# A change to a kernel

A Trainium2 kernel in Tile. Each change is traced through the code before it is run; then its result is given, and at the end why.

## The inputs

From the reference program:

~~~python
D_MODEL = 2048
BATCH = 1
SEQ = 1024
DEPTH = 1
DEC_BATCH = 8
DEC_SEQ = 8
PAST_LEN = 8192
PAGE_SIZE = 128
MIX = D_MODEL
W_A = MIX // 2
H_A = 16
HD_A = W_A // H_A
CONV_A = 4
C_LRU = 8.0
W_B = MIX // 4
CONV_B = 31
W_C = MIX // 4
H_C = 8
HD_C = W_C // H_C
CHUNK = 128
EPS = 1e-6
SPLITS = (W_A, W_A, W_B, W_B, W_B, W_C, W_C, W_C)
IN_COLS = sum(SPLITS)
kernel_name = "hybrid_lru_conformer_gmlp_decoder_step"
_first_inputs = setup_inputs
_narrow_inputs = setup_inputs
~~~

The reference program's inputs, by name, type and shape:

~~~text
x_prompt: float32 [1, 1024, 2048]
x_sample: float32 [8, 8, 2048]
c_prompt: float32 [1, 2048]
c_sample: float32 [8, 2048]
state_lru_conv: float32 [1, 8, 3, 1024]
state_lru_h: float32 [1, 8, 1024]
state_ccm_conv: float32 [1, 8, 30, 512]
norm_g: float32 [1, 2048]
w_ada: float32 [1, 2048, 6144]
b_ada: float32 [1, 6144]
w_in: float32 [1, 2048, 5120]
conv_a_w: float32 [1, 4, 1024]
conv_a_b: float32 [1, 1024]
lru_wa: float32 [1, 16, 64, 64]
lru_ba: float32 [1, 1024]
lru_wi: float32 [1, 16, 64, 64]
lru_bi: float32 [1, 1024]
lru_lam: float32 [1, 1024]
conv_b_w: float32 [1, 31, 512]
conv_b_b: float32 [1, 512]
ln_b_g: float32 [1, 512]
ln_b_b: float32 [1, 512]
ln_c_g: float32 [1, 512]
ln_c_b: float32 [1, 512]
gmlp_ws: float32 [1, 8, 128, 128]
gmlp_bs: float32 [1, 8, 128]
w_out: float32 [1, 2048, 2048]
final_g: float32 [2048]
~~~

## The kernel

This version passes the check below.

~~~python
from contextlib import ExitStack
import concourse.bass as bass
import concourse.tile as tile
from concourse import mybir
from concourse.masks import make_identity
from concourse._compat import with_exitstack
F32 = mybir.dt.float32
F32R = mybir.dt.float32r
AF = mybir.ActivationFunctionType
ALU = mybir.AluOpType
PSUM = bass.MemoryType.PSUM
P = 128
KT = 16
EPS = 1e-6
T0 = 512
NS = 64
T1 = T0 + NS
TM = T1
VEC = {}
_off = 0
for _n, _w in (("norm_g", 16), ("b_ada", 48), ("caw", 32), ("cab", 8), ("lba", 8), ("lbi", 8),
               ("lam", 8), ("cbw", 124), ("cbb", 4), ("lbg", 4), ("lbb", 4), ("lcg", 4),
               ("lcb", 4), ("fg", 16), ("h0", 64), ("sxa", 192), ("sglu", 960)):
    VEC[_n] = (_off, _w)
    _off += _w
NV = _off
XA, GA, GLA, GLB, GB, UU, VV, GC = 0, 8, 16, 20, 24, 28, 32, 36
IN_GROUP = [VV, VV + 1, VV + 2, VV + 3, GLB, GLA]
IN_SINGLE = ([GLB + 1, GLA + 1, GC, GC + 1, UU, UU + 1, UU + 2, UU + 3, GC + 2, GC + 3]
             + [GLB + 2, GLA + 2, XA, XA + 1, GA, GLB + 3, GLA + 3, XA + 2, GA + 1, XA + 3, GA + 2,
                XA + 4, GA + 3, XA + 5, GA + 4, GB, XA + 6, GA + 5, GB + 1, XA + 7, GA + 6, GB + 2,
                GB + 3, GA + 7])
OUT_K = [12, 13, 14, 15, 0, 1, 2, 3, 4, 8, 5, 9, 6, 10, 11, 7]
N_GRP = 6
N_OUT1 = 10
@with_exitstack
def decoder_layer(ctx: ExitStack, tc: tile.TileContext, a):
    nc = tc.nc
    cpool = ctx.enter_context(tc.tile_pool(name="cpool", bufs=1))
    xp = ctx.enter_context(tc.tile_pool(name="xp", bufs=17))
    mp = ctx.enter_context(tc.tile_pool(name="mp", bufs=16))
    sp_ = ctx.enter_context(tc.tile_pool(name="sp", bufs=4))
    wp = ctx.enter_context(tc.tile_pool(name="wp", bufs=2))
    stp = ctx.enter_context(tc.tile_pool(name="stp", bufs=2))
    pmm = ctx.enter_context(tc.tile_pool(name="pmm", bufs=3, space=PSUM))
    pmi = ctx.enter_context(tc.tile_pool(name="pmi", bufs=2, space=PSUM))
    HP = 4000
    def mi(name):
        return pmi.tile([P, 512], F32, tag="mi", name=name)
    vec = cpool.tile([P, NV], F32, name="vec")
    cT = cpool.tile([P, KT, 9], F32, name="cT")
    nc.sync.dma_start(cT, a["cT"])
    def vs(n, i=None, w=1):
        o, k = VEC[n]
        if i is None:
            return vec[:, o:o + k]
        return vec[:, o + i * w:o + (i + 1) * w]
    ident = cpool.tile([P, P], F32, name="ident")
    make_identity(nc, ident)
    sel = cpool.tile([P, 9], F32, name="sel")
    nc.vector.tensor_tensor(sel[0:18, :], ident[0:18, 0:9], ident[0:18, 9:18], op=ALU.add)
    one_d = cpool.tile([P, P], F32, name="one_d")
    nc.gpsimd.memset(one_d, 1.0 / 2048.0)
    one_c = cpool.tile([P, P], F32, name="one_c")
    nc.gpsimd.memset(one_c, 1.0 / 512.0)
    adam = cpool.tile([P, 48, 9], F32, name="adam")
    bs = cpool.tile([P, 4, P], F32, name="bs")
    sp8 = cpool.tile([P, 8], F32, name="sp8")
    nsp8 = cpool.tile([P, 8], F32, name="nsp8")
    car_xa = cpool.tile([P, 8, 3], F32, name="car_xa")
    car_h = cpool.tile([P, 8], F32, name="car_h")
    car_glu = cpool.tile([P, 4, 30], F32, name="car_glu")
    hs_out = cpool.tile([P, 8, 8], F32, name="hs_out")
    cs = cpool.tile([P, KT * 18 + 110], F32R, name="cs")
    nc.gpsimd.memset(car_xa, 0.0)
    nc.gpsimd.memset(car_h, 0.0)
    nc.gpsimd.memset(car_glu, 0.0)
    def split(raw, hi, lo):
        nc.scalar.copy(hi, raw)
        nc.vector.tensor_tensor(lo, raw, hi.bitcast(F32), op=ALU.subtract)
    def load_w(src, n):
        with tc.high_priority(HP):
            raw = wp.tile([P, 1024], F32, tag="wr", name="w_raw", bufs=3)
            nc.sync.dma_start(raw[:, :n], src)
            hi = wp.tile([P, 1024], F32R, tag="wh", name="w_hi")
            lo = wp.tile([P, 1024], F32R, tag="wl", name="w_lo")
            split(raw[:, :n], hi[:, :n], lo[:, :n])
        return hi, lo
    def small_w(src, rows, mask):
        raw = wp.tile([P, 256], F32, tag="sr", name="s_raw")
        n = src.shape[-1]
        nc.sync.dma_start(raw[0:rows, :n], src)
        if mask:
            v3 = raw[0:rows, :n].rearrange("p (a b) -> p a b", a=2)
            nc.gpsimd.affine_select(v3, v3, pattern=[[0, 2], [1, n // 2]], compare_op=ALU.is_ge,
                                    fill=0.0, base=0, channel_multiplier=-1)
        hi = wp.tile([P, 256], F32R, tag="sh", name="s_hi")
        lo = wp.tile([P, 256], F32R, tag="sl", name="s_lo")
        split(raw[0:rows, :n], hi[0:rows, :n], lo[0:rows, :n])
        return hi, lo
    def mm3(out, wh, wl, xh, xl, start, stop):
        nc.tensor.matmul(out, wh, xh, start=start, stop=False)
        nc.tensor.matmul(out, wh, xl, start=False, stop=False)
        nc.tensor.matmul(out, wl, xh, start=False, stop=stop)
    sg = cpool.tile([P, KT, 9], F32, name="sg")
    nc.scalar.activation(sg, cT, AF.Sigmoid)
    nc.vector.tensor_tensor(sg, sg, cT, op=ALU.mult)
    nc.gpsimd.memset(cs[:, KT * 18:].bitcast(F32), 0.0)
    cs3 = cs[:, :KT * 18].rearrange("p (k n) -> p k n", n=18)
    nc.scalar.copy(cs3[:, :, 0:9], sg)
    nc.vector.tensor_tensor(cs3[:, :, 9:18], sg, cs3[:, :, 0:9].bitcast(F32), op=ALU.subtract)
    def ada_chunk(n):
        ps = pmm.tile([P, 2, 512], F32, tag="mm", name="ps_ada")[:, 0, :]
        for b in range(8):
            hi, lo = load_w(a["w_ada"][n, b], 1024)
            for j in range(2):
                k = 2 * b + j
                st = cs[:, k * 18:k * 18 + P]
                nc.tensor.matmul(ps, st, hi[:, j * 512:(j + 1) * 512], start=(k == 0), stop=False)
                nc.tensor.matmul(ps, st, lo[:, j * 512:(j + 1) * 512], start=False, stop=(k == 15))
        ada_fin(n, ps)
    def ada_fin(n, ps):
        with tc.high_priority(HP):
            rows = sp_.tile([P, 512], F32, tag="xr", name="rows")
            nc.scalar.copy(rows[0:18, :], ps[0:18, :])
            pt = mi("ps_adat")
            for j in range(4):
                nc.tensor.matmul(pt[:, j * 9:(j + 1) * 9], rows[0:18, j * P:(j + 1) * P],
                                 sel[0:18, :], start=True, stop=True)
            dst = adam[:, n * 4:n * 4 + 4, :]
            o = VEC["b_ada"][0] + n * 4
            nc.vector.tensor_tensor(dst, pt[:, 0:36].rearrange("p (a b) -> p a b", b=9),
                                    vec[:, o:o + 4].unsqueeze(2).to_broadcast([P, 4, 9]), op=ALU.add)
            if 4 <= n < 8:
                o = VEC["norm_g"][0] + (n - 4) * 4
                nc.vector.scalar_tensor_tensor(
                    dst, dst, 1.0, vec[:, o:o + 4].unsqueeze(2).to_broadcast([P, 4, 9]),
                    op0=ALU.add, op1=ALU.mult)
    def halves(T):
        return [(0, 512)] if T == T0 else [(0, 288), (288, 576)]
    def rstd_of(src, T, ones, pool, tag):
        nch = T // P + (1 if T % P else 0)
        R = pool.tile([P, TM], F32, tag=tag, name="rstd", bufs=1 if tag == "R0" else None)
        pv = mi("ps_var")
        w = min(T, T0) // P
        for c in range(nch):
            n = min(P, T - c * P)
            nc.tensor.matmul(pv[0:n, c:c + 1], src[:, c * P:c * P + n], ones[:, 0:1], start=True, stop=True)
        st = stp.tile([P, 4, 8], F32, tag="st", name="st")
        v, r, q = st[:, 0, 0:nch], st[:, 1, 0:nch], st[:, 2, 0:nch]
        groups = [(P, 0, w)] + ([(T - T0, w, nch)] if nch > w else [])
        for (p, u, e) in groups:
            v, r, q = st[0:p, 0, u:e], st[0:p, 1, u:e], st[0:p, 2, u:e]
            nc.vector.tensor_scalar(v, pv[0:p, u:e], EPS, None, op0=ALU.add)
            nc.scalar.activation(q, v, AF.Sqrt)
            nc.vector.reciprocal(r, q)
            nc.vector.tensor_tensor(q, r, r, op=ALU.mult)
            nc.vector.tensor_tensor(q, q, v, op=ALU.mult)
            nc.vector.tensor_scalar(q, q, -0.5, 1.5, op0=ALU.mult, op1=ALU.add)
            nc.vector.tensor_tensor(r, r, q, op=ALU.mult)
        for (u, e) in ((0, T0), (T0, T)):
            if u == e:
                continue
            pb = mi("ps_bc")
            for c in range(u // P, (e + P - 1) // P):
                n = min(P, e - c * P)
                o = c * P - u
                nc.tensor.matmul(pb[:, o:o + n], st[0:n, 1, c:c + 1].to_broadcast([n, P]), ident[0:n, 0:n],
                                 start=True, stop=True)
            nc.scalar.copy(R[:, u:e], pb[:, 0:e - u])
        return R
    def norm_x(k, x, R, T):
        sh, sc = adam[:, k, :], adam[:, 16 + k, :]
        hi = xp.tile([P, TM], F32R, tag="xh", name="xn_hi")
        lo = xp.tile([P, TM], F32R, tag="xl", name="xn_lo")
        nc.vector.scalar_tensor_tensor(x[:, :T0], x[:, :T0], sc[:, 0:1], R[:, :T0], op0=ALU.mult, op1=ALU.mult)
        nc.scalar.activation(hi[:, :T0], x[:, :T0], AF.Identity, bias=sh[:, 0:1])
        nc.vector.scalar_tensor_tensor(lo[:, :T0], x[:, :T0], sh[:, 0:1], hi[:, :T0].bitcast(F32),
                                       op0=ALU.add, op1=ALU.subtract)
        if T > T0:
            s3 = x[:, T0:T1].rearrange("p (b l) -> p b l", l=8)
            nc.vector.tensor_tensor(x[:, T0:T1], x[:, T0:T1], R[:, T0:T1], op=ALU.mult)
            nc.vector.tensor_tensor(s3, s3, sc[:, 1:9].unsqueeze(2).to_broadcast([P, 8, 8]), op=ALU.mult)
            nc.vector.tensor_tensor(s3, s3, sh[:, 1:9].unsqueeze(2).to_broadcast([P, 8, 8]), op=ALU.add)
            nc.scalar.copy(hi[:, T0:T1], x[:, T0:T1])
            nc.vector.tensor_tensor(lo[:, T0:T1], x[:, T0:T1], hi[:, T0:T1].bitcast(F32), op=ALU.subtract)
        return hi, lo
    def pview(ps, j, T):
        return ps[:, j, :] if T == T0 else ps[:, :, :288]
    def sview(t, T):
        return t[:, :T0] if T == T0 else t[:, :T1].rearrange("p (a b) -> p a b", a=2)
    def mm_unit(ps, j, wh, wl, xh, xl, T, start, stop):
        if T == T0:
            mm3(ps[:, j, :], wh, wl, xh[:, :T0], xl[:, :T0], start, stop)
        else:
            for (h, (u, v)) in enumerate(halves(T)):
                mm3(ps[:, h, :v - u], wh, wl, xh[:, u:v], xl[:, u:v], start, stop)
    R_next = {}
    def stats_x1(tp):
        acc = tp.tile([P, TM], F32, tag="t", name="acc_x")
        for k in range(KT):
            x = sp_.tile([P, TM], F32, tag="xr", name="x_s")
            nc.sync.dma_start(x[:, :T1], a["x1"][k])
            if k == 0:
                nc.scalar.activation(acc[:, :T1], x[:, :T1], AF.Square)
            else:
                nc.scalar.activation(x[:, :T1], x[:, :T1], AF.Square)
                nc.vector.tensor_tensor(acc[:, :T1], acc[:, :T1], x[:, :T1], op=ALU.add)
        R_next["R"] = rstd_of(acc, T1, one_d, tp, "t")
    class Part:
        pass
    def run_mix(tp, part, T):
        samp = T > T0
        mx = {}
        pads = {}
        sigs = {}
        def mxt(k):
            if k not in mx:
                mx[k] = mp.tile([P, TM], F32, tag="mx", name=f"mx{k}")
            return mx[k]
        def tt(name, dt=F32):
            return tp.tile([P, TM], dt, tag="t", name=name)
        def layernorm(vsrc):
            s = tt("ln_s")
            nc.vector.tensor_tensor(s[:, :T], vsrc[0][:, :T], vsrc[1][:, :T], op=ALU.add)
            nc.vector.tensor_tensor(s[:, :T], s[:, :T], vsrc[2][:, :T], op=ALU.add)
            nc.vector.tensor_tensor(s[:, :T], s[:, :T], vsrc[3][:, :T], op=ALU.add)
            for (u, v) in halves(T):
                ps = mi("ps_mean")
                nc.tensor.matmul(ps[:, :v - u], one_c, s[:, u:v], start=True, stop=True)
                for i in range(4):
                    nc.vector.tensor_tensor(vsrc[i][:, u:v], vsrc[i][:, u:v], ps[:, :v - u], op=ALU.subtract)
            s2 = tt("ln_s2")
            nc.scalar.activation(s2[:, :T], vsrc[0][:, :T], AF.Square)
            for i in range(1, 4):
                q = tt("ln_q")
                nc.scalar.activation(q[:, :T], vsrc[i][:, :T], AF.Square)
                nc.vector.tensor_tensor(s2[:, :T], s2[:, :T], q[:, :T], op=ALU.add)
            rs = rstd_of(s2, T, one_c, tp, "t")
            for i in range(4):
                nc.vector.tensor_tensor(vsrc[i][:, :T], vsrc[i][:, :T], rs[:, :T], op=ALU.mult)
        def group_c():
            vt = [mxt(12 + i) for i in range(4)]
            layernorm(vt)
            for i in range(4):
                v = vt[i]
                nc.scalar.activation(v[:, :T], v[:, :T], AF.Identity, scale=vs("lcg", i), bias=vs("lcb", i))
                if samp:
                    nc.sync.dma_start(a["o_vn"][i], v[:, T0:T1])
                wh, wl = small_w(a["ws"][i], P, True)
                th = tt("tok_h", F32R)
                tl = tt("tok_l", F32R)
                pt = mi("ps_tr")
                for c in range(4):
                    nc.tensor.transpose(pt[:, c * P:(c + 1) * P], v[:, c * P:(c + 1) * P], ident)
                nc.scalar.copy(th[:, :T0], pt)
                nc.vector.tensor_tensor(tl[:, :T0], pt, th[:, :T0].bitcast(F32), op=ALU.subtract)
                if samp:
                    uh, ul = small_w(a["wss"][i], NS, True)
                    sh = tp.tile([P, P], F32R, tag="tsh", name="ts_h", bufs=1)
                    sl = tp.tile([P, P], F32R, tag="tsl", name="ts_l", bufs=1)
                    p2 = mi("ps_trs")
                    nc.tensor.transpose(p2[0:NS, 0:P], v[:, T0:T1], ident)
                    nc.scalar.copy(sh[0:NS, :], p2[0:NS, 0:P])
                    nc.vector.tensor_tensor(sl[0:NS, :], p2[0:NS, 0:P], sh[0:NS, :].bitcast(F32), op=ALU.subtract)
                for cc in range(2):
                    pm = mi("ps_mix")
                    for c in range(2):
                        q = 2 * cc + c
                        mm3(pm[:, c * 256:(c + 1) * 256], th[:, q * P:(q + 1) * P], tl[:, q * P:(q + 1) * P],
                            wh, wl, True, True)
                    for h in range(2):
                        r = slice(h * 64, (h + 1) * 64)
                        src = pm.rearrange("p (c x t) -> p c x t", c=2, x=2)[r, :, h, :]
                        dst = v[r, cc * 256:(cc + 1) * 256].rearrange("p (c t) -> p c t", c=2)
                        nc.vector.tensor_tensor(dst, src, bs[r, i:i + 1, :].to_broadcast([64, 2, P]), op=ALU.add)
                if samp:
                    p3 = mi("ps_mixs")
                    mm3(p3[:, 0:P], sh[0:NS, :], sl[0:NS, :], uh[0:NS, 0:P], ul[0:NS, 0:P], True, True)
                    for h in range(2):
                        r = slice(h * 64, (h + 1) * 64)
                        src = p3[r, h * 64:(h + 1) * 64].rearrange("p (b t) -> p b t", t=8)
                        dst = v[r, T0:T1].rearrange("p (b t) -> p b t", t=8)
                        nc.vector.tensor_tensor(dst, src, bs[r, i:i + 1, 0:8].to_broadcast([64, 8, 8]), op=ALU.add)
        def put_pad(pad, H, write):
            write(pad[:, H:H + T0] if not samp else None)
        def conv(pad, H, out, wname, bname, i):
            W = H + 1
            w = vs(wname, i, W)
            b = vs(bname, i)
            nc.vector.tensor_scalar(out[:, :T0], pad[:, 0:T0], w[:, 0:1], b, op0=ALU.mult, op1=ALU.add)
            for j in range(1, W):
                nc.vector.scalar_tensor_tensor(out[:, :T0], pad[:, j:j + T0], w[:, j:j + 1], out[:, :T0],
                                               op0=ALU.mult, op1=ALU.add)
            if samp:
                ps3 = pad[:, H + T0:].rearrange("p (b l) -> p b l", b=8)
                o3 = out[:, T0:T1].rearrange("p (b l) -> p b l", b=8)
                nc.vector.tensor_scalar(o3, ps3[:, :, 0:8], w[:, 0:1], b, op0=ALU.mult, op1=ALU.add)
                for j in range(1, W):
                    nc.vector.scalar_tensor_tensor(o3, ps3[:, :, j:j + 8], w[:, j:j + 1], o3,
                                                   op0=ALU.mult, op1=ALU.add)
        def pieces(ps, j, pad, H):
            if not samp:
                return [(ps[:, j, :], pad[:, H:H + T0], 0, T0)]
            p3 = pad[:, H + T0:].rearrange("p (b l) -> p b l", b=8)
            return [(ps[:, 0, 0:288], pad[:, H:H + 288], 0, 288),
                    (ps[:, 1, 0:224], pad[:, H + 288:H + T0], 288, T0),
                    (ps[:, 1, 224:288].rearrange("p (b l) -> p b l", b=8), p3[:, :, H:], T0, T1)]
        def hist(pad, H, car, state):
            nc.gpsimd.tensor_copy(pad[:, 0:H], car)
            if samp:
                p3 = pad[:, H + T0:].rearrange("p (b l) -> p b l", b=8)
                nc.gpsimd.tensor_copy(p3[:, :, 0:H], state.rearrange("p (b l) -> p b l", b=8))
        def new_hist(pad, H, car, state):
            nc.gpsimd.tensor_copy(car, pad[:, T0:T0 + H])
            if samp:
                p3 = pad[:, H + T0:].rearrange("p (b l) -> p b l", b=8)
                nc.gpsimd.tensor_copy(state.rearrange("p (b l) -> p b l", b=8), p3[:, :, 8:8 + H])
        def glu(i, ps, j):
            H = 30
            pad = tp.tile([P, H + T0 + 8 * (H + 8)], F32, tag="pb", name="pad_b", bufs=2)
            state = vs("sglu", i, 240)
            hist(pad, H, car_glu[:, i, :], state)
            with tc.high_priority(HP // 2):
                s = sigs.pop(i)
                for (src, dst, u, v) in pieces(ps, j, pad, H):
                    sv = s[:, u:v] if len(src.shape) == 2 else s[:, u:v].rearrange("p (b l) -> p b l", b=8)
                    nc.vector.tensor_tensor(dst, src, sv, op=ALU.mult)
            new_hist(pad, H, car_glu[:, i, :], state)
            with tc.high_priority(-300):
                conv(pad, H, mxt(8 + i), "cbw", "cbb", i)
            def ln_b():
                bt = [mxt(8 + q) for q in range(4)]
                layernorm(bt)
                for q in range(4):
                    z = bt[q]
                    s = tt("lb_s")
                    nc.scalar.activation(s[:, :T], z[:, :T], AF.Sigmoid, scale=vs("lbg", q), bias=vs("lbb", q))
                    nc.vector.tensor_scalar(z[:, :T], z[:, :T], vs("lbg", q), vs("lbb", q), op0=ALU.mult, op1=ALU.add)
                    nc.vector.tensor_tensor(z[:, :T], z[:, :T], s[:, :T], op=ALU.mult)
            if i == 3:
                defer(3, ln_b)
        def lru(i, ps, j):
            H = 3
            pad = tp.tile([P, H + T0 + 8 * (H + 8)], F32, tag="pa", name="pad_a", bufs=2)
            state = vs("sxa", i, 24)
            hist(pad, H, car_xa[:, i, :], state)
            with tc.high_priority(HP // 2):
                for (src, dst, u, v) in pieces(ps, j, pad, H):
                    nc.scalar.copy(dst, src)
            new_hist(pad, H, car_xa[:, i, :], state)
            xc = tt("xac")
            conv(pad, H, xc, "caw", "cab", i)
            xh = tt("xac_h", F32R)
            xl = tt("xac_l", F32R)
            split(xc[:, :T], xh[:, :T], xl[:, :T])
            wh, wl = small_w(a["lruw"][i], P, False)
            defer(1, lambda: lru2(i, xc, xh, xl, wh, wl))
        def lru2(i, xc, xh, xl, wh, wl):
            r = tt("gate_r")
            ig = tt("gate_i")
            for (g, dst, bn) in ((0, r, "lba"), (1, ig, "lbi")):
                for (u, v) in halves(T):
                    pg = mi("ps_gate")
                    mm3(pg[:, :v - u], wh[:, g * P:(g + 1) * P], wl[:, g * P:(g + 1) * P],
                        xh[:, u:v], xl[:, u:v], True, True)
                    nc.scalar.activation(dst[:, u:v], pg[:, :v - u], AF.Sigmoid, bias=vs(bn, i))
            th = tt("tanh")
            nc.scalar.activation(th[:, :T], r[:, :T], AF.Tanh, scale=sp8[:, i:i + 1])
            nc.scalar.activation(r[:, :T], r[:, :T], AF.Exp, scale=nsp8[:, i:i + 1])
            nc.vector.tensor_tensor(ig[:, :T], ig[:, :T], xc[:, :T], op=ALU.mult)
            nc.scalar.activation(xc[:, :T], r[:, :T], AF.Square)
            nc.vector.scalar_tensor_tensor(th[:, :T], xc[:, :T], 1.0, th[:, :T], op0=ALU.add, op1=ALU.mult)
            nc.scalar.activation(th[:, :T], th[:, :T], AF.Sqrt)
            nc.vector.tensor_tensor(ig[:, :T], ig[:, :T], th[:, :T], op=ALU.mult)
            h = mxt(i)
            nc.vector.tensor_tensor_scan(h[:, :T0], r[:, :T0], ig[:, :T0], car_h[:, i:i + 1],
                                         op0=ALU.mult, op1=ALU.add)
            nc.gpsimd.tensor_copy(car_h[:, i:i + 1], h[:, T0 - 1:T0])
            if samp:
                a0 = r[:, T0:T1].rearrange("p (b l) -> p b l", b=8)[:, :, 0]
                b0 = ig[:, T0:T1].rearrange("p (b l) -> p b l", b=8)[:, :, 0]
                tmp = tp.tile([P, 8], F32, tag="tmp8", name="tmp8", bufs=2)
                nc.vector.tensor_tensor(tmp, a0, vs("h0", i, 8), op=ALU.mult)
                nc.vector.tensor_tensor(b0, b0, tmp, op=ALU.add)
                nc.vector.memset(a0, 0.0)
                nc.vector.tensor_tensor_scan(h[:, T0:T1], r[:, T0:T1], ig[:, T0:T1], 0.0,
                                             op0=ALU.mult, op1=ALU.add)
                nc.gpsimd.tensor_copy(hs_out[:, i, :], h[:, T0:T1].rearrange("p (b l) -> p b l", b=8)[:, :, 7])
        def gated(k, pv):
            with tc.high_priority(HP // 2):
                s = tt("gsig")
                nc.scalar.activation(sview(s, T), pv, AF.Sigmoid)
                nc.vector.tensor_tensor(sview(s, T), pv, sview(s, T), op=ALU.mult)
            m = mxt(k)
            nc.vector.tensor_tensor(m[:, :T], m[:, :T], s[:, :T], op=ALU.mult)
        def finish(ct, ps, j):
            pv = pview(ps, j, T)
            if ct >= GC:
                gated(12 + ct - GC, pv)
            elif ct >= VV:
                with tc.high_priority(HP // 2):
                    nc.scalar.copy(sview(mxt(12 + ct - VV), T), pv)
                if ct == VV + 3:
                    group_c()
            elif ct >= UU:
                with tc.high_priority(HP // 2):
                    u = tt("u")
                    nc.scalar.copy(sview(u, T), pv)
                m = mxt(12 + ct - UU)
                nc.vector.tensor_tensor(m[:, :T], m[:, :T], u[:, :T], op=ALU.mult)
            elif ct >= GB:
                gated(8 + ct - GB, pv)
            elif ct >= GLB:
                with tc.high_priority(HP // 2):
                    s = tt("glu_s")
                    nc.scalar.activation(sview(s, T), pv, AF.Sigmoid)
                sigs[ct - GLB] = s
            elif ct >= GLA:
                glu(ct - GLA, ps, j)
            elif ct >= GA:
                gated(ct - GA, pv)
            else:
                lru(ct, ps, j)
        todo = []
        clock = [0]
        def defer(n, fn):
            todo.append((clock[0] + n, fn))
        def step(last=False):
            clock[0] += 1
            ready = [f for (t, f) in todo if last or t <= clock[0]]
            todo[:] = [(t, f) for (t, f) in todo if not (last or t <= clock[0])]
            for f in ready:
                f()
        part.finish = finish
        part.step = step
        part.mx = mx
    def k_group(cts, src_of, xs, T):
        n = len(cts)
        if T == T0:
            tiles = [pmm.tile([P, 2, 512], F32, tag="mm", name="ps_g") for _ in range((n + 1) // 2)]
            loc = [(tiles[c // 2], c % 2) for c in range(n)]
        else:
            loc = [(pmm.tile([P, 2, 512], F32, tag="mm", name="ps_g"), 0) for _ in range(n)]
        for k in range(KT):
            xh, xl = xs(k)
            hi, lo = load_w(src_of(k), n * P)
            for c in range(n):
                mm_unit(loc[c][0], loc[c][1], hi[:, c * P:(c + 1) * P], lo[:, c * P:(c + 1) * P],
                        xh, xl, T, k == 0, k == KT - 1)
        return loc
    def single(src, xs, T):
        ps = pmm.tile([P, 2, 512], F32, tag="mm", name="ps_s")
        for h in range(2):
            hi, lo = load_w(src[h], 1024)
            for kk in range(8):
                k = h * 8 + kk
                xh, xl = xs(k)
                mm_unit(ps, 0, hi[:, kk * P:(kk + 1) * P], lo[:, kk * P:(kk + 1) * P], xh, xl, T,
                        k == 0, k == KT - 1)
        return ps
    def out_part(tp, T, xd, yd, mx, sizes):
        conv_ = {}
        def xs(j):
            if j not in conv_:
                m = mx[OUT_K[j]]
                hi = xp.tile([P, TM], F32R, tag="xh", name="m_hi")
                lo = xp.tile([P, TM], F32R, tag="xl", name="m_lo")
                with tc.high_priority(HP // 2):
                    split(m[:, :T], hi[:, :T], lo[:, :T])
                conv_[j] = (hi, lo)
            return conv_[j]
        acc = tp.tile([P, TM], F32, tag="t", name="acc_y")
        ys = {}
        def evac(d, ps, j):
            x = sp_.tile([P, TM], F32, tag="xr", name="x_r")
            with tc.high_priority(HP // 2):
                nc.sync.dma_start(x[:, :T], xd[d])
                y = mp.tile([P, TM], F32, tag="mx", name=f"y{d}")
                g = adam[:, 32 + d, :]
                if T == T0:
                    nc.vector.scalar_tensor_tensor(y[:, :T], ps[:, j, :], g[:, 0:1], x[:, :T], op0=ALU.mult, op1=ALU.add)
                else:
                    nc.vector.scalar_tensor_tensor(y[:, 0:288], ps[:, 0, 0:288], g[:, 0:1], x[:, 0:288],
                                                   op0=ALU.mult, op1=ALU.add)
                    nc.vector.scalar_tensor_tensor(y[:, 288:T0], ps[:, 1, 0:224], g[:, 0:1], x[:, 288:T0],
                                                   op0=ALU.mult, op1=ALU.add)
                    y3 = y[:, T0:T1].rearrange("p (b l) -> p b l", b=8)
                    nc.vector.tensor_tensor(y3, ps[:, 1, 224:288].rearrange("p (b l) -> p b l", b=8),
                                            g[:, 1:9].unsqueeze(2).to_broadcast([P, 8, 8]), op=ALU.mult)
                    nc.vector.tensor_tensor(y[:, T0:T1], y[:, T0:T1], x[:, T0:T1], op=ALU.add)
            if not ys:
                nc.scalar.activation(acc[:, :T], y[:, :T], AF.Square)
            else:
                nc.scalar.activation(x[:, :T], y[:, :T], AF.Square)
                nc.vector.tensor_tensor(acc[:, :T], acc[:, :T], x[:, :T], op=ALU.add)
            ys[d] = y
        d = 0
        for n in sizes:
            loc = k_group(list(range(n)), lambda j: a["wo_g"][j][:, d * P:(d + n) * P], xs, T)
            for c in range(n):
                evac(d + c, *loc[c])
            d += n
        while d < KT:
            ps = single(a["wo_s"][d - N_GRP], xs, T)
            evac(d, ps, 0)
            d += 1
        R = rstd_of(acc, T, one_d, tp, "t")
        for d in range(KT):
            y = ys[d]
            nc.vector.scalar_tensor_tensor(y[:, :T], y[:, :T], vs("fg", d), R[:, :T], op0=ALU.mult, op1=ALU.mult)
            nc.sync.dma_start(yd[d], y[:, :T])
    apool = tc.tile_pool(name="apool", bufs=7)
    ap = apool.__enter__()
    x0 = []
    acc0 = ap.tile([P, T0], F32, tag="acc0", name="acc0", bufs=1)
    for k in range(KT):
        x = mp.tile([P, TM], F32, tag="mx", name=f"x0_{k}")
        nc.sync.dma_start(x[:, :T0], a["x0"][k])
        x0.append(x)
    for k in range(KT):
        x = x0[k]
        if k == 0:
            nc.scalar.activation(acc0, x[:, :T0], AF.Square)
        else:
            sq = sp_.tile([P, TM], F32, tag="xr", name="x_sq")
            nc.scalar.activation(sq[:, :T0], x[:, :T0], AF.Square)
            nc.vector.tensor_tensor(acc0, acc0, sq[:, :T0], op=ALU.add)
    nc.sync.dma_start(vec, a["vec"])
    xn = {}
    gt = [pmm.tile([P, 2, 512], F32, tag="mm", name="ps_g") for _ in range(3)]
    def k_step(k):
        hi, lo = load_w(a["wi_g"][k], N_GRP * P)
        xh, xl = xn[k]
        for c in range(N_GRP):
            mm_unit(gt[c // 2], c % 2, hi[:, c * P:(c + 1) * P], lo[:, c * P:(c + 1) * P],
                    xh, xl, T0, k == 0, k == KT - 1)
    ada_ps = {}
    def ada_block(n, b):
        if b == 0:
            ada_ps[n] = mi("ps_ada")
        ps = ada_ps[n]
        with tc.high_priority(HP):
            raw = ap.tile([P, 1024], F32, tag="ar", name="w_raw")
            nc.sync.dma_start(raw, a["w_ada"][n, b])
            hl = []
            for j in range(2):
                hi = xp.tile([P, TM], F32R, tag="xh", name="ada_hi")
                lo = xp.tile([P, TM], F32R, tag="xl", name="ada_lo")
                split(raw[:, j * 512:(j + 1) * 512], hi[:, :512], lo[:, :512])
                hl.append((hi, lo))
        for j in range(2):
            k = 2 * b + j
            st = cs[:, k * 18:k * 18 + P]
            nc.tensor.matmul(ps, st, hl[j][0][:, :512], start=(k == 0), stop=False)
            nc.tensor.matmul(ps, st, hl[j][1][:, :512], start=False, stop=(k == 15))
        if b == 7:
            ada_fin(n, ps)
    for i in range(4):
        for s_ in range(4):
            for q in range(4):
                f = 4 * s_ + q
                ada_block(i if f < 8 else 4 + i, f % 8)
            if i > 0:
                k_step(4 * (i - 1) + s_)
        with tc.high_priority(HP):
            if i == 0:
                R0 = rstd_of(acc0, T0, one_d, ap, "R0")
            for q in range(4 * i, 4 * i + 4):
                xn[q] = norm_x(q, x0[q], R0, T0)
    for k in range(12, 16):
        k_step(k)
    loc = [(gt[c // 2], c % 2) for c in range(N_GRP)]
    nc.sync.dma_start(bs, a["bs"])
    apool.__exit__(None, None, None)
    tp = ctx.enter_context(tc.tile_pool(name="tp", bufs=10, reuse_waits="tile"))
    lam = vs("lam")
    sw = [cpool.tile([P, 8], F32, name=f"sw{i}") for i in range(4)]
    nc.vector.tensor_scalar(sw[0], lam, -1.0, None, op0=ALU.mult)
    nc.vector.tensor_tensor(sw[0], sw[0], lam, op=ALU.max)
    nc.scalar.activation(sw[1], sw[0], AF.Exp, scale=-1.0)
    nc.vector.tensor_scalar(sw[2], sw[1], 2.0, None, op0=ALU.add)
    nc.vector.reciprocal(sw[2], sw[2])
    nc.vector.tensor_tensor(sw[1], sw[1], sw[2], op=ALU.mult)
    nc.vector.tensor_tensor(sw[2], sw[1], sw[1], op=ALU.mult)
    nc.vector.tensor_scalar(sw[3], sw[2], 1.0 / 17.0, 1.0 / 15.0, op0=ALU.mult, op1=ALU.add)
    for n in (13, 11, 9, 7, 5, 3, 1):
        nc.vector.tensor_tensor(sw[3], sw[3], sw[2], op=ALU.mult)
        nc.vector.tensor_scalar(sw[3], sw[3], 1.0 / n, None, op0=ALU.add)
    nc.vector.tensor_tensor(sw[3], sw[3], sw[1], op=ALU.mult)
    nc.vector.tensor_scalar(sw[0], lam, -1.0, 0.0, op0=ALU.mult, op1=ALU.max)
    nc.vector.scalar_tensor_tensor(sp8, sw[3], 2.0, sw[0], op0=ALU.mult, op1=ALU.add)
    nc.vector.tensor_scalar(sp8, sp8, 8.0, None, op0=ALU.mult)
    nc.vector.tensor_scalar(nsp8, sp8, -1.0, None, op0=ALU.mult)
    part = Part()
    run_mix(tp, part, T0)
    for c, ct in enumerate(IN_GROUP):
        part.finish(ct, *loc[c])
    for n, ct in enumerate(IN_SINGLE):
        ps = single(a["wi_s"][n], lambda k: xn[k], T0)
        part.step()
        part.finish(ct, ps, 0)
        if n in (4, 8, 12, 16):
            ada_chunk(7 + n // 4)
        if n == 20:
            stats_x1(tp)
    part.step(True)
    out_part(tp, T0, a["x0"], a["y0"], part.mx, [6])
    R1 = R_next["R"]
    xn1 = {}
    def xs1(k):
        if k not in xn1:
            x = sp_.tile([P, TM], F32, tag="xr", name="x_n")
            with tc.high_priority(HP // 2):
                nc.sync.dma_start(x[:, :T1], a["x1"][k])
                xn1[k] = norm_x(k, x, R1, T1)
        return xn1[k]
    part = Part()
    run_mix(tp, part, T1)
    for g in range(2):
        loc = k_group(IN_GROUP[3 * g:3 * g + 3], lambda k: a["wi_g"][k][:, g * 384:(g + 1) * 384], xs1, T1)
        for c in range(3):
            part.finish(IN_GROUP[3 * g + c], *loc[c])
    for n, ct in enumerate(IN_SINGLE):
        ps = single(a["wi_s"][n], xs1, T1)
        part.step()
        part.finish(ct, ps, 0)
    part.step(True)
    nc.sync.dma_start(a["o_xa_p"], car_xa)
    nc.sync.dma_start(a["o_h_p"], car_h)
    nc.sync.dma_start(a["o_glu_p"], car_glu)
    nc.sync.dma_start(a["o_xa_s"], vs("sxa"))
    nc.sync.dma_start(a["o_glu_s"], vs("sglu"))
    nc.sync.dma_start(a["o_h_s"], hs_out)
    out_part(tp, T1, a["x1"], a["y1"], part.mx, [3, 3])
_OUTS = [("y0", (KT, P, T0)), ("y1", (KT, P, T1)), ("o_xa_p", (P, 8, 3)), ("o_h_p", (P, 8)),
         ("o_glu_p", (P, 4, 30)), ("o_xa_s", (P, 192)), ("o_h_s", (P, 8, 8)), ("o_glu_s", (P, 960)),
         ("o_vn", (4, P, NS))]
def _layout(inp):
    import numpy as np
    g = {k: np.asarray(v) for k, v in inp.items()}
    f = np.float32
    def cm(v, n):
        return v.reshape(n, P).T
    d = {}
    xT = np.ascontiguousarray(g["x_prompt"][0].T).reshape(KT, P, 1024)
    sT = np.ascontiguousarray(g["x_sample"].reshape(NS, 2048).T).reshape(KT, P, NS)
    d["x0"] = xT[:, :, :512]
    d["x1"] = np.concatenate([xT[:, :, 512:], sT], axis=2)
    c = np.concatenate([g["c_prompt"], g["c_sample"]], axis=0)
    d["cT"] = c.T.reshape(KT, P, 9).transpose(1, 0, 2)
    d["w_ada"] = g["w_ada"][0].reshape(8, 2, P, 12, 512).transpose(3, 0, 2, 1, 4).reshape(12, 8, P, 1024)
    w = g["w_in"][0].reshape(KT, P, 40, P)
    d["wi_g"] = w[:, :, IN_GROUP, :].reshape(KT, P, N_GRP * P)
    d["wi_s"] = (w[:, :, IN_SINGLE, :].reshape(2, 8, P, len(IN_SINGLE), P)
                 .transpose(3, 0, 2, 1, 4).reshape(len(IN_SINGLE), 2, P, 1024))
    w = g["w_out"][0].reshape(KT, P, 16, P)[OUT_K]
    d["wo_g"] = w[:, :, :N_GRP, :].reshape(KT, P, N_GRP * P)
    d["wo_s"] = (w[:, :, N_GRP:, :].reshape(2, 8, P, N_OUT1, P)
                 .transpose(3, 0, 2, 1, 4).reshape(N_OUT1, 2, P, 1024))
    parts = [cm(g["norm_g"][0], 16), cm(g["b_ada"][0], 48),
             g["conv_a_w"][0].reshape(4, 8, P).transpose(2, 1, 0).reshape(P, 32),
             cm(g["conv_a_b"][0], 8), cm(g["lru_ba"][0], 8), cm(g["lru_bi"][0], 8), cm(g["lru_lam"][0], 8),
             g["conv_b_w"][0].reshape(31, 4, P).transpose(2, 1, 0).reshape(P, 124),
             cm(g["conv_b_b"][0], 4), cm(g["ln_b_g"][0], 4), cm(g["ln_b_b"][0], 4),
             cm(g["ln_c_g"][0], 4), cm(g["ln_c_b"][0], 4), cm(g["final_g"], 16),
             g["state_lru_h"][0].reshape(8, 8, P).transpose(2, 1, 0).reshape(P, 64),
             g["state_lru_conv"][0].reshape(8, 3, 8, P).transpose(3, 2, 0, 1).reshape(P, 192),
             g["state_ccm_conv"][0].reshape(8, 30, 4, P).transpose(3, 2, 0, 1).reshape(P, 960)]
    d["vec"] = np.concatenate(parts, axis=1)
    lw = np.zeros((8, P, 2, P), f)
    for h in range(16):
        r = slice((h % 2) * 64, (h % 2) * 64 + 64)
        lw[h // 2, r, 0, r] = g["lru_wa"][0, h]
        lw[h // 2, r, 1, r] = g["lru_wi"][0, h]
    d["lruw"] = lw.reshape(8, P, 256)
    ws = g["gmlp_ws"][0]
    d["ws"] = ws.reshape(4, 2, P, P).transpose(0, 3, 1, 2).reshape(4, P, 256)
    wss = np.zeros((4, NS, 2, NS), f)
    for h in range(8):
        for b in range(8):
            s = slice(8 * b, 8 * b + 8)
            wss[h // 2, s, h % 2, s] = ws[h, :8, :8].T
    d["wss"] = wss.reshape(4, NS, 128)
    d["bs"] = np.repeat(g["gmlp_bs"][0].reshape(4, 2, 1, P), 64, axis=2).transpose(1, 2, 0, 3).reshape(P, 4, P)
    return {k: np.ascontiguousarray(v, dtype=f) for k, v in d.items()}
def kernel(**inputs):
    import numpy as np
    import concourse.bacc as _bacc
    from concourse.bass_utils import run_bass_kernel_spmd as _run
    arrays = _layout(inputs)
    nc = _bacc.Bacc("TRN2", target_bir_lowering=False, num_devices=1)
    args = {}
    for name, v in arrays.items():
        args[name] = nc.dram_tensor(name, v.shape, F32, kind="ExternalInput").ap()
    for name, shape in _OUTS:
        args[name] = nc.dram_tensor(name, shape, F32, kind="ExternalOutput").ap()
    with tile.TileContext(nc) as tc:
        decoder_layer(tc, args)
    r = _run(nc, [arrays], core_ids=[0]).results[0]
    y0 = r["y0"].reshape(2048, T0)
    y1 = r["y1"].reshape(2048, T1)
    yp = np.ascontiguousarray(np.concatenate([y0, y1[:, :T0]], axis=1).T)[None]
    ys = np.ascontiguousarray(y1[:, T0:].T).reshape(8, 8, 2048)
    def cc(v):
        return np.ascontiguousarray(v)
    xap = cc(r["o_xa_p"].transpose(2, 1, 0)).reshape(1, 1, 3, 1024)
    hp = cc(r["o_h_p"].T).reshape(1, 1, 1024)
    glp = cc(r["o_glu_p"].transpose(2, 1, 0)).reshape(1, 1, 30, 512)
    xas = cc(r["o_xa_s"].reshape(P, 8, 8, 3).transpose(2, 3, 1, 0)).reshape(1, 8, 3, 1024)
    hs = cc(r["o_h_s"].transpose(2, 1, 0)).reshape(1, 8, 1024)
    gls = cc(r["o_glu_s"].reshape(P, 4, 8, 30).transpose(2, 3, 1, 0)).reshape(1, 8, 30, 512)
    vn = cc(r["o_vn"].reshape(4, P, 8, 8).transpose(2, 3, 0, 1)).reshape(1, 8, 8, 512)
    return yp, ys, xap, hp, glp, xas, hs, gls, vn
~~~

## The check

Each version is built for the chip and then run in the instruction-level simulator with its race detector on. The run must end, and the outputs must be finite and agree with the reference within bounds. A version can fail by a data race, a semaphore race, a deadlock, NaN or inf, wrong values, a read of memory that it has not written, or a refusal by the build. The simulator fills memory that was never written with NaN and refuses most reads of bytes that still belong to an earlier tile. Tile gives a tile its slot at its first write; tiles of one tag take their slots in the order in which the code first writes them, while other ready work may be reordered; a deadlock over slots is found when the kernel is built.

## Change 1, to the kernel above

~~~diff
--- before.py
+++ after.py
@@ -49,7 +49,8 @@
         return pmi.tile([P, 512], F32, tag="mi", name=name)
     vec = cpool.tile([P, NV], F32, name="vec")
     cT = cpool.tile([P, KT, 9], F32, name="cT")
-    nc.sync.dma_start(cT, a["cT"])
+    with tc.high_priority():
+        nc.sync.dma_start(cT, a["cT"])
     def vs(n, i=None, w=1):
         o, k = VEC[n]
         if i is None:
@@ -102,13 +103,14 @@
         nc.tensor.matmul(out, wh, xh, start=start, stop=False)
         nc.tensor.matmul(out, wh, xl, start=False, stop=False)
         nc.tensor.matmul(out, wl, xh, start=False, stop=stop)
-    sg = cpool.tile([P, KT, 9], F32, name="sg")
-    nc.scalar.activation(sg, cT, AF.Sigmoid)
-    nc.vector.tensor_tensor(sg, sg, cT, op=ALU.mult)
-    nc.gpsimd.memset(cs[:, KT * 18:].bitcast(F32), 0.0)
-    cs3 = cs[:, :KT * 18].rearrange("p (k n) -> p k n", n=18)
-    nc.scalar.copy(cs3[:, :, 0:9], sg)
-    nc.vector.tensor_tensor(cs3[:, :, 9:18], sg, cs3[:, :, 0:9].bitcast(F32), op=ALU.subtract)
+    with tc.high_priority():
+        sg = cpool.tile([P, KT, 9], F32, name="sg")
+        nc.scalar.activation(sg, cT, AF.Sigmoid)
+        nc.vector.tensor_tensor(sg, sg, cT, op=ALU.mult)
+        nc.gpsimd.memset(cs[:, KT * 18:].bitcast(F32), 0.0)
+        cs3 = cs[:, :KT * 18].rearrange("p (k n) -> p k n", n=18)
+        nc.scalar.copy(cs3[:, :, 0:9], sg)
+        nc.vector.tensor_tensor(cs3[:, :, 9:18], sg, cs3[:, :, 0:9].bitcast(F32), op=ALU.subtract)
     def ada_chunk(n):
         ps = pmm.tile([P, 2, 512], F32, tag="mm", name="ps_ada")[:, 0, :]
         for b in range(8):
@@ -514,19 +516,17 @@
     ap = apool.__enter__()
     x0 = []
     acc0 = ap.tile([P, T0], F32, tag="acc0", name="acc0", bufs=1)
-    for k in range(KT):
-        x = mp.tile([P, TM], F32, tag="mx", name=f"x0_{k}")
-        nc.sync.dma_start(x[:, :T0], a["x0"][k])
-        x0.append(x)
-    for k in range(KT):
-        x = x0[k]
-        if k == 0:
-            nc.scalar.activation(acc0, x[:, :T0], AF.Square)
-        else:
-            sq = sp_.tile([P, TM], F32, tag="xr", name="x_sq")
-            nc.scalar.activation(sq[:, :T0], x[:, :T0], AF.Square)
-            nc.vector.tensor_tensor(acc0, acc0, sq[:, :T0], op=ALU.add)
-    nc.sync.dma_start(vec, a["vec"])
+    def load_x0(k):
+        with tc.high_priority(HP):
+            x = mp.tile([P, TM], F32, tag="mx", name=f"x0_{k}")
+            nc.sync.dma_start(x[:, :T0], a["x0"][k])
+            x0.append(x)
+            if k == 0:
+                nc.scalar.activation(acc0, x[:, :T0], AF.Square)
+            else:
+                sq = sp_.tile([P, TM], F32, tag="xr", name="x_sq")
+                nc.scalar.activation(sq[:, :T0], x[:, :T0], AF.Square)
+                nc.vector.tensor_tensor(acc0, acc0, sq[:, :T0], op=ALU.add)
     xn = {}
     gt = [pmm.tile([P, 2, 512], F32, tag="mm", name="ps_g") for _ in range(3)]
     def k_step(k):
@@ -561,6 +561,11 @@
             for q in range(4):
                 f = 4 * s_ + q
                 ada_block(i if f < 8 else 4 + i, f % 8)
+                if i == 0:
+                    load_x0(f)
+                    if f == 7:
+                        with tc.high_priority(HP):
+                            nc.sync.dma_start(vec, a["vec"])
             if i > 0:
                 k_step(4 * (i - 1) + s_)
         with tc.high_priority(HP):
~~~

### Trace

1. The diff, hunk by hunk.
 - Hunk 1: the load of `cT` (cpool, `[P, 16, 9]`) goes under `tc.high_priority()`; same queue, same bytes.
 - Hunk 2: `sg`, the tail memset of `cs` and the two halves of `cs3` go under `tc.high_priority()`; same tiles, same order of lines.
 - Hunk 3: the 16 loads of `x0` (tag "mx", pool `mp`) and the sum of squares into `acc0` (scratch tag "xr", pool `sp`) become `load_x0(k)`, under `high_priority(HP)`. The line `nc.sync.dma_start(vec, a["vec"])` leaves this place.
 - Hunk 4: inside the `i == 0` pass, `load_x0(f)` follows each `ada_block`, and the load of `vec` is put after `load_x0(7)` when `f == 7`.

2. Hunk 1. `cT` has one writer, the DMA, and its readers are the `nc.scalar.activation(sg, cT, AF.Sigmoid)` and the multiply after it, both later in the code. A priority changes which ready instruction is picked, while the read-after-write edge from the DMA stays. Closed.

3. Hunk 2. Writers and readers of `cs`: the memset writes columns 288 to 397 through `cs[:, KT * 18:]`, and 16·18 + 110 = 398 is the tile's width. The copy writes `cs3[:, :, 0:9]`, and the subtraction reads those and writes `cs3[:, :, 9:18]`. The first matmul reader is `st = cs[:, k * 18:k * 18 + P]` inside `ada_block`, later in the code. At k = 15 it spans 270 to 397, inside the tile. `sg` and `cs3` are still bound in the function's scope, since a `with` makes no scope. No operand changes engine: memset on GpSimd in SBUF, copy on ScalarE, subtract on VectorE. Closed.

4. Hunk 3, list order and slots of "mx". Does `x0[q]` exist when `norm_x(q, x0[q], R0, T0)` wants it? `f = 4 * s_ + q` runs 0, 1, …, 15 while `i == 0`, so `load_x0` is called 16 times with k = 0 to 15 in order, and `x0.append(x)` leaves `x0[k]` at index k. The first `norm_x` call comes after the `s_` loop of i = 0, so the list has 16 entries. Pool `mp` has 16 buffers, and 16 tiles are written, as before. Closed.

5. `acc0`. k = 0 writes it with `nc.scalar.activation(acc0, x[:, :T0], AF.Square)`, and k = 1 to 15 add to it. `rstd_of(acc0, T0, one_d, ap, "R0")` is called once after f = 15, so it sees the first write and all 15 additions. `acc0` keeps its own tag with `bufs=1` in `apool`, and `apool` is left only after the i loop. Closed.

6. Tag "xr", four buffers in `sp_`. Could the mixture of `sq` tiles and the `rows` tile of `ada_fin` make a cycle? First writes in code order: `rows` for n = 0 comes at f = 7, after the squares of k = 1 to 6 and before that of k = 7. Each `sq` is released by its add into `acc0`, which depends only on the x loads and earlier adds. `rows` is released by the four small matmuls, which need the `pt` slot from "mi" (two buffers). At f = 7 only `ps_ada` of n = 0 is live in "mi", so `pt` gets the second one. At f = 15 the same holds for n = 4, since `ada_ps[0]` is finished with by then. No `sq` waits for anything behind `rows` except through slot turnover in that order. No cycle from this tag.

7. Tags "xh", "xl" and "ar". `ada_block` is untouched: two hi/lo pairs per block out of 17 buffers, one raw out of 7, each released by split or matmul. The x0 work takes none of them. Closed.

8. Hunk 4, the load of `vec`. Who writes `vec` before its first read? In the printed code the only writer of the tile ahead of the loop was `nc.sync.dma_start(vec, a["vec"])`, now deferred. Its readers must be listed: `vs(...)` views in `rstd_of`? No, that function uses `EPS` and `ones` only. `norm_x` reads `adam`, not `vec`. `ada_fin` reads `vec` directly: `vec[:, o:o + 4].unsqueeze(2).to_broadcast([P, 4, 9])` with `o = VEC["b_ada"][0] + n * 4`, and for 4 ≤ n < 8 also the `norm_g` columns.

9. When is `ada_fin` first called? `ada_block(n, b)` ends with `if b == 7: ada_fin(n, ps)`. In the pass i = 0 the call is `ada_block(i if f < 8 else 4 + i, f % 8)`. The trips:
 - f = 0: `ada_block(0, 0)`, then `load_x0(0)`. No reader of `vec`.
 - f = 6: `ada_block(0, 6)`, then `load_x0(6)`. No reader of `vec`.
 - f = 7: `ada_block(0, 7)`. Here b = 7, so `ada_fin(0, ps)` runs inside this call. With `norm_g` 16 columns wide, `VEC["b_ada"][0]` is 16, and the add reads `vec[:, 16:20]`. Only after the call returns come `load_x0(7)` and then `if f == 7: … nc.sync.dma_start(vec, a["vec"])`.
 - f = 15: `ada_block(4, 7)` reads `vec[:, 32:36]` and `vec[:, 0:4]`, after the load. That one is in order.

10. Can the higher priority of the DMA bring it ahead of the add? The load sits under `tc.high_priority(HP)`, but so does the body of `ada_fin`. More to the point, dependencies are recorded in the order in which the code issues instructions. At the add no write of `vec` has been seen, so there is no read-after-write edge to the DMA. The later DMA instead takes a write-after-read edge on the add, so it is held behind the read. Priority picks among ready instructions and cannot undo that edge. The read at f = 7 is therefore before the only write on every schedule.

11. What does the read meet? `vec` is a cpool tile whose slot is given at its first write, and no write precedes. The bytes of columns 16 to 19 have never been written for this tile: either the read is refused as of an unwritten tile or it gets the NaN fill. Left to run, the NaN would go into `adam[:, 0:4, :]`, then through `sh` in `norm_x` of k = 0 to 3 into every matmul sum. The offending event itself is the read of `vec`.

12. Remaining places. The later `vec` readers (`lam`, conv weights, `b_ada` for n ≥ 4) all follow the DMA. For n = 1, 2, 3 `ada_fin` runs in later passes of i. No other moved writer has a reader ahead of it.

13. Weighing. The priorities, the x0 interleaving and the slot turnover close. The one fault is certain: `ada_fin(0, ps)` at f = 7 reads `vec[:, 16:20]` one call before the code loads `vec`, and no edge can order it after. The forecast is a failure by a read of a tile that has not been written; NaN in `adam` would be its consequence, and a complaint by the builder over an unplaced tile is the less likely way to see it.

Verdict before the run: it reads memory that it has not written, or goes out of bounds (chance of passing: 3 in 100).

### Result

The version read memory that it had not written, or went out of bounds.

~~~text
RuntimeError: Attempt to read data for sbuf tensor vec_79 (id: 6) accessed memory that's uninitialized
~~~

## Trying a fix

Steps 8 to 11 found this fault: the message's `vec_79` is the tile `vec`, read by `ada_fin(0, ps)` inside the call at f = 7, one call ahead of its load. The repair must issue the load before that call; f = 6 keeps it deferred.

~~~diff
--- before.py
+++ after.py
@@ -564,5 +564,5 @@
                 if i == 0:
                     load_x0(f)
-                    if f == 7:
+                    if f == 6:
                         with tc.high_priority(HP):
                             nc.sync.dma_start(vec, a["vec"])
~~~

The load of `vec` is now issued after `load_x0(6)` and before `ada_block(0, 7)`, so the add in `ada_fin(0, ps)` takes a read-after-write edge on it. It still happens once, into a tile with its own slot, and no tile count or space total changes. The remaining risk is a second fault in the interleaved `x0` work, which the first failure could have hidden; the trace makes that unlikely. Chance of passing: 93 in 100.

The patched version passed the check.

The patched version passed, with the load of `vec` still inside the interleaved loop; it was not run on a chip. The patch cures the fault: the add in `ada_fin(0, ps)` now depends on the load. It gives up one block of deferral and nothing else of the change. The forecast's risk of a second fault did not come about. The code shows no other place to mend, and no hunk was tested alone.

## Why change 1 failed

The deciding rule comes from the code and the message: bytes that a VectorE instruction such as this add reads must be written, in code order, before the read, and a priority does not reverse that order. The add in `ada_fin` also stands in the original kernel, where the load of `vec` ahead of the whole loop protected it.

A chip would be harmed too (not run): by the code, the add takes stale SBUF bytes in place of `b_ada`.

The trace in hindsight. The forecast was right. Step 9 decided it, with its hand-run of f = 7, and step 10 closes the escape by priority.

Step 10 has false words: "before the only write". `vec` is written again by `new_hist`, through the `state` views of `vs("sxa", i, 24)` and `vs("sglu", i, 240)` when `samp` holds. Those writes hit other columns and come in the second part, so the finding stands. Step 8 is loose in saying that `rstd_of` uses `EPS` and `ones` only: it also reads `src` and `ident`, but nothing of `vec`.

Step 11 left two outcomes open, refusal or NaN fill; the result settles it as a refused read of uninitialized bytes. The pass of the patched version, which moves only the load of `vec`, agrees with the trace's finding that the "xr" slots form no cycle.

To carry over. When a load is moved into a loop, find the first iteration whose calls read the tile, including reads nested in a helper's last-block branch, and check that the load is issued earlier in code order; a priority does not put a later write ahead of an earlier read.
